# A change to a kernel

A Trainium2 kernel in raw Bass. Each change is traced through the code before it is run; then its result is given, and at the end why.

## The inputs

From the reference program:

~~~python
D_MODEL = 1024
BATCH = 1
SEQ = 256
DEPTH = 2
HEAD_DIM = 64
HEADS_PER_GROUP = 4
GROUP_WIDTH = HEADS_PER_GROUP * HEAD_DIM
N_MIXERS = 4
D_MIX = N_MIXERS * GROUP_WIDTH
MLA_Q_RANK = 192
MLA_KV_RANK = 128
MLA_NOPE_DIM = HEAD_DIM
MLA_ROPE_DIM = 32
MLA_V_DIM = HEAD_DIM
ROPE_THETA = 10000.0
Q_BLOCK = 128
MOBA_BLOCK = 256
MOBA_TOPK = 3
MOBA_Q_CHUNK = 32
CONV_WIDTH = 31
NUM_BUCKETS = 32
MAX_DISTANCE = 1024
NORM_EPS = 1e-6
COLS_MLA = MLA_Q_RANK + MLA_KV_RANK + MLA_ROPE_DIM
COLS_SB = 3 * GROUP_WIDTH
COLS_MOBA = 3 * GROUP_WIDTH
COLS_CONV = 2 * GROUP_WIDTH
COLS_GATE = D_MIX
D_IN_PROJ = COLS_MLA + COLS_SB + COLS_MOBA + COLS_CONV + COLS_GATE
SPLITS = [COLS_MLA, COLS_MLA + COLS_SB, COLS_MLA + COLS_SB + COLS_MOBA,
          COLS_MLA + COLS_SB + COLS_MOBA + COLS_CONV]
CHUNK = 64
N_MIXERS_2 = 2
GLA_HEADS = 4
GLA_DK = D_MODEL // 2
GLA_DV = D_MODEL
GLA_DK_HEAD = GLA_DK // GLA_HEADS
GLA_DV_HEAD = GLA_DV // GLA_HEADS
GLA_GATE_RANK = 16
MAX_REL = 128
def setup_inputs(seed=0):
    out = dict(first_inputs(seed))
    for name, value in second_inputs(seed + 1).items():
        if name != "x":
            out[name + "_2"] = value
    return out
def setup_inputs(seed=0):
    import zlib
    import numpy as np
    out = dict(_drawn_inputs(seed))
    spreads = {}
    factors = {'mla_q_norm_g': 5.222,
     'mla_kv_norm_g': 2.984,
     'conv_ln_b': 3.386,
     'gla_b_gk_2': 7.111,
     'gla_g_norm_2': 23.59,
     'att_b_in_2': 7.52,
     'att_rel_bias_2': 5.903}
    for name, (base, spread) in spreads.items():
        noise = np.random.default_rng([zlib.crc32(name.encode()), seed]).standard_normal(out[name].shape)
        drawn = base * np.exp(spread * noise) if base else spread * noise
        out[name] = __import__('jax').numpy.asarray(drawn.astype(out[name].dtype))
    for name, factor in factors.items():
        out[name] = (out[name] * factor).astype(out[name].dtype)
    return out
~~~

## The kernel

This version passes the check below. Parts that the changes do not touch are left out, as marked.

~~~python
from contextlib import ExitStack
import math
import concourse.bass as bass
from concourse import mybir
import numpy as np
F32 = mybir.dt.float32
U32 = mybir.dt.uint32
I32 = mybir.dt.int32
ALU = mybir.AluOpType
ACT = mybir.ActivationFunctionType
P = 128
S = 256
NT = S // P
D = 1024
KC = D // P
DEPTH = 2
EPS = 1e-6
ROOT_GUESS = 0x5F3759DF
H = 4
# ... lines 20 to 29 left out
UNIT = 2048
SLOTS = 6
# ... lines 32 to 39 left out
(U_MLA0, U_MLA1, U_CA, U_CG, U_BQ, U_BK, U_V0, U_V1, U_CQ, U_CK, U_G0, U_G1, U_G2, U_G3,
 U_O0, U_O1, U_O2, U_O3) = W_AT
# ... lines 42 to 52 left out
ALPHA = (2.0 * DEPTH) ** 0.25
LN_EPS = 1e-5
ATT_H = 16
GROUPS = 16
B_ADA, B_LNG, B_LNB, B_GN, B_QK = 0, 64, 88, 112, 120
NCOLB = 136
ARENA = 21104
AG = 9
NG = 16 + AG
N_GLA = DEPTH * U1
N_FF0 = N_GLA + NG
# ... lines 64 to 74 stand in the diff
        self.sem, self.per = sem, per
    def at(self, layer, k):
        return layer * self.per + k if self.per else k
class Chain:
    def __init__(self, eng, sem):
        self.eng, self.sem, self.n = eng, sem, 0
    def do(self, ins):
        ins.then_inc(self.sem, 1)
        self.n += 1
    def pass_waits(self):
        self.eng.sem_inc(self.sem, 1)
        self.n += 1
    def sync(self, back=0):
        self.eng.wait_ge(self.sem, self.n - back)
def build(nc, x, units, cols, small, post_g, consts, onehot, rel_bias, ccol, crow_in, colb_in, ada_rows,
          ln_rows, low_in, gk_in, att_line, v_row, out):
    with ExitStack() as ctx:
# ... lines 92 to 97 left out
        psum = ctx.enter_context(nc.psum_tensor("bank", [P, 8 * 512], F32))
        bank = [psum[:, 512 * i:512 * (i + 1)] for i in range(8)]
        G, A = bank[:4], bank[4:]
# ... lines 101 to 106 left out
        raw = sb("raw", [P, SLOTS, UNIT])
        xt = sb("xt", [P, NT, D])
# ... lines 109 to 111 left out
        yT = sb("yT", [P, KC, S])
        ada = sb("ada", [P, 2 * D])
        acc = sb("acc", [P, DEPTH, 4 * KC])
# ... lines 115 to 143 left out
        bst = sb("bst", [P, NT, 12])
        bag = sb("bag", [P, NT, 2])
        eps, eps_x = sb("eps", [P, 1]), sb("eps_x", [P, 1])
        pre = sb("pre", [P, DEPTH, KC])
        ssx, ssy, ybias, yneg = sb("ssx", [P, NT]), sb("ssy", [P, 2 * NT]), sb("ybias", [P, NT]), sb("yneg", [P, NT])
        root, neg, inv, err, rst = (sb(n, [P, NT]) for n in ("root", "neg", "inv", "err", "rst"))
# ... lines 150 to 193 left out
        at = views()
        at(NCOL + NSMALL + D + H * S)
        mu_cn, ct_qn = at(NT * MLA_IN + NT * (QR + KVR)), at(3 * S + NT * H * QD)
        OUT_W = DEPTH * [[[lbeta[:, 0:D], nl[:, 0:D], flat3(qT), flat3(kT)],
                 [flat4(qkB), flat4(qkC), mu_cn[:, 0:D], ct_qn[:, 0:D]]]]
        OUT_D = DEPTH * [[[b.rearrange("p (k n) -> p k n", k=2) for b in (
# ... lines 200 to 202 left out
        OUT_S = [ct_qn[:, D:D + 512], flat4(kn)[:, 0:512], flat3(th), flat4(va)]
        view2 = views()
        gate_row = view2(3, D)
# ... lines 206 to 208 left out
        ytmp = view2(NT, D)
# ... lines 210 to 212 left out
        state = view3(3, H, S)
        la, las = (state[:, i].rearrange("p h s -> p (h s)").rearrange("p (t d) -> p t d", t=NT) for i in range(2))
        cum = state[:, 2]
        epos, eneg, eend = view3(H, S), view3(H, S), view3(H, S)
        qf, qb, kf, kb, ke = (view3(H, S) for _ in range(5))
        ken = view3(NT, H, P)
        vg = yT.rearrange("p k s -> p (k s)").rearrange("p (t d) -> p t d", t=NT)
        att = view3(H, NT, P)
# ... lines 221 to 236 left out
        used = [sem(f"used{i}") for i in range(SLOTS)]
# ... lines 238 to 242 left out
        act_step, dve_step = sem("act_step"), sem("dve_step")
# ... lines 244 to 288 left out
        modc_used, coef_ready, gate_used = event("modc_used", 2), event("coef_ready", 2), event("gate_used", 2)
        tp_ready = event("tp_ready", 4)
        y_part, eps_ready = sem("y_part"), sem("eps_ready")
        var_ready, root_ready = event("var_ready", NT), event("root_ready", NT)
# ... lines 293 to 299 left out
        og_psum, og_sq, og_ready, ogp_ready, yg_ready = (sem(n) for n in (
            "og_psum", "og_sq", "og_ready", "ogp_ready", "yg_ready"))
# ... lines 302 to 306 left out
        GATE_ROW = {(0, 0): 0, (0, 1): 1, (1, 0): 0, (1, 1): 2}
        wsum = yT[:].rearrange("p a b -> p (a b)").rearrange("p (i n) -> p i n", i=4)
        wsum_last = gateT[:].rearrange("p a b -> p (a b)").rearrange("p (i n) -> p i n", i=4)
        usum = [b[:].rearrange("p a b -> p (a b)").rearrange("p (i k n) -> p i k n", i=4, k=4) for b in (ytmp, gateT)]
        SB = G + A[1:4]
        OUT_PARTS = ((0, slice(0, D)), (1, slice(0, 512)), (1, slice(512, D)))
# ... lines 313 to 315 left out
        asum = [b.rearrange("p (i k n) -> p i k n", i=4, k=4) for b in (
            arena[:, stay:stay + UNIT], gateT[:].rearrange("p a b -> p (a b)"), ytmp[:].rearrange("p a b -> p (a b)"))]
# ... lines 318 to 322 left out
        MIX_SUMS = [four(flat((ytmp, gateT)[u % 2])) for u in range(7)]
        MIX_SUMS.append(four(state[:, 0:2].rearrange("p i h s -> p (i h s)")))
        MIX_BANKS = ((G[2], G[3]), (A[2], A[3]), (G[2], G[3]), (A[2], A[3]), (A[0], A[1]), (A[2], A[3]),
                     (G[0], G[1]), (G[2], G[3]))
        MIX_OUT = [[ke[:, 2 * u + c].rearrange("p (t n) -> p t n", t=NT) for c in range(2)] for u in range(2)]
        MIX_OUT += [[vg[:, :, S * u + c * P:S * u + (c + 1) * P] for c in range(2)] for u in range(4)]
        MIX_OUT += [[gateT[:, 2 * u + c].rearrange("p (t n) -> p t n", t=NT) for c in range(2)] for u in range(2)]
        mix_tmp = [b[:, 0:384].rearrange("p (i n) -> p i n", i=3) for b in (
            ken.rearrange("p t h d -> p (t h d)"), cum.rearrange("p h s -> p (h s)"))]
        msum_ready, mtsum_ready, mix_drained = (sem(n) for n in ("msum_ready", "mtsum_ready", "mix_drained"))
        w_gated, sum_ready, dev_ready = (sem(n) for n in ("w_gated", "sum_ready", "dev_ready"))
        sx, nmean = sb("sx", [P, 2 * NT]), sb("nmean", [P, NT])
# ... lines 335 to 341 stand in the diff
            eng.wait_ge(landed[n % SLOTS], 16 * (turns + n // SLOTS + 1))
        def wait_used(eng, turns, n):
            eng.wait_ge(used[n % SLOTS], turns + n // SLOTS + 1)
        N_UNITS = units.shape[0]
        block = ctx.enter_context(nc.Block())
        @block.sync
        def _(sp):
            sp.dma_start(cact[:], ccol).then_inc(ccol_in, 16)
            sp.dma_start(xt[:, 0, :], x[0, 0:P, :]).then_inc(x_in[0], 16)
            sp.dma_start(ident, consts[:, K_ID:K_ID + P]).then_inc(ident_in, 16)
            sp.dma_start(xt[:, 1, :], x[0, P:S, :]).then_inc(x_in[1], 16)
            for s in range(SLOTS):
                sp.dma_start(raw[:, s, :], units[s, :, :]).then_inc(landed[s], 16)
# ... lines 355 to 358 left out
            with sp.Fori(1, N_UNITS // SLOTS) as i:
                for s in range(SLOTS):
                    sp.wait_ge(used[s], i)
                    sp.dma_start(raw[:, s, :], units[i * SLOTS + s, :, :]).then_inc(landed[s], 16)
            for i, (t, c) in enumerate(OUT_PARTS):
                sp.wait_ge(xu_ready.sem, xu_ready.at(3, i + 1))
                sp.dma_start(out[0, t * P:(t + 1) * P, c], xt[:, t, c]).then_inc(y_out, 16)
            sp.wait_ge(y_out, 16 * len(OUT_PARTS))
        @block.gpsimd
        def _(pool):
            ch = Chain(pool, pool_step)
            pool.memset(zeros[:], 0.0).then_inc(zeros_ready, 1)
            pool.memset(eps[:], LN_EPS).then_inc(eps_ready, 1)
            pool.memset(eps_x[:], EPS).then_inc(eps_ready, 1)
            pool.memset(relb[:], 1.0).then_inc(ones_ready, 1)
            for l in range(DEPTH):
# ... lines 375 to 397 left out
            for l in range(1, DEPTH):
                layer_vectors(l)
            pool.wait_ge(x_new.sem, 2 * DEPTH + 2)
            pool.dma_start(gate_row[:].rearrange("p r d -> p (r d)"), ada_rows[:, 0:3 * D].to_broadcast([P, 3 * D])).then_inc(row_in, 16)
            pool.dma_start(ln_row[:].rearrange("p g d -> p (g d)"), ln_rows[0, :, :].to_broadcast([P, 2 * D])).then_inc(lnrow_in, 16)
            pool.memset(low[0:32, :], 1.0).then_inc(low_ones, 1)
            pool.memset(att[:], 0.0).then_inc(att_zero, 1)
# ... lines 405 to 409 left out
            pool.dma_start(gate_row[:, 0, :], ada_rows[:, 3 * D:].to_broadcast([P, D])).then_inc(row_in, 16)
            pool.dma_start(vrow[:], v_row.to_broadcast([P, D])).then_inc(line2_in, 16)
            def quad_weights(u):
                n = N_ATT + 3 + u
                w = raw[:, n % SLOTS, :].rearrange("p (k n) -> p k n", k=KC)
# ... lines 415 to 420 left out
                ch.do(pool.tensor_tensor(d[:, 2], a[0][0], a[1][0], ALU.subtract))
                ch.sync(1)
                ch.do(pool.tensor_tensor(d[:, 1], d[:, 0], a[0][0], ALU.subtract))
                ch.sync()
                pool.tensor_tensor(d[:, 3], a[0][1], d[:, 1], ALU.subtract).then_inc(asum_ready, 1)
# ... lines 426 to 457 left out
            pool.wait_ge(gate_used.sem, 4)
            n = N_FF1 + 2 * GROUPS - 1
            wait_landed(pool, 0, n)
            for c in range(2):
                w = raw[:, n % SLOTS, c * D:(c + 1) * D]
                pool.tensor_tensor(w, w, gate_row[:, GATE_ROW[1, 1], :], ALU.mult).then_inc(w_gated, 1)
        @block.scalar
        def _(act):
# ... lines 466 to 483 left out
            def x_square(l, t):
                act.wait_ge(x_new.sem, x_new.at(l, t + 1))
                ch.do(act.activation(nl[:, 0:D], xt[:, t, :], ACT.Square, accum_out=ssx[:, t:t + 1]))
# ... lines 487 to 507 left out
            def root_of(s, t):
                act.wait_ge(var_ready.sem, var_ready.at(s, t + 1))
                act.activation(root[:, t:t + 1], bag[:, t, 1:2], ACT.Sqrt, bias=eps[:]).then_inc(root_ready.sem, 1)
# ... lines 511 to 521 left out
            act.wait_ge(pre_in, 16 * DEPTH)
            layer_input(0, 0)
            for l in range(DEPTH):
# ... lines 525 to 650 left out
            act.activation(epos[:], cum[:], ACT.Exp).then_inc(decay_ready, 1)
            act.activation(eneg[:], cum[:], ACT.Exp, scale=-1.0).then_inc(decay_ready, 1)
# ... lines 653 to 658 left out
            for t in range(NT):
                act.activation(ken[:, t].rearrange("p h d -> p (h d)"), G[2 + t][:], ACT.Copy).then_inc(ken_ready, 1)
            def gates(g0):
                for g in (g0, g0 + 1):
# ... lines 663 to 666 left out
                    else:
                        wait_used(act, 0, N_GLA + GW_AT[8 + g])
# ... lines 669 to 671 left out
            for g in range(2):
                act.activation(state[:, 0, 2 * g:2 * g + 2, :], G[g][:], ACT.Copy).then_inc(st0_ready, 1)
# ... lines 674 to 722 left out
        def _(dve):
# ... lines 724 to 738 left out
            def row_unit(n, before, i, dst):
                wait_landed(dve, 0, n)
                for c in range(2):
# ... lines 742 to 752 left out
                    else:
                        ins.then_inc(used[n % SLOTS], 1)
            def column_unit(n, dst):
                wait_landed(dve, 0, n)
                ch.pass_waits()
                for c in range(2):
# ... lines 759 to 763 left out
                    else:
                        ins.then_inc(used[n % SLOTS], 1)
# ... lines 766 to 799 left out
            def head_max(h0, j, banks, bias, scale, again=False):
# ... lines 801 to 804 left out
                ch.pass_waits()
# ... lines 806 to 821 left out
            def coefficients(s):
                lay, i = s // 2, s % 2
                c = slice(16 * i, 16 * (i + 1))
                wait_used(dve, 0, (A_AT[A1 - 1], U1 + A_AT[A1 - 1], ADA_1[19], ADA_1[19])[s])
# ... lines 826 to 850 left out
            def x_scale(l, t):
# ... lines 852 to 854 left out
                dve.tensor_scalar(xs[:, t, :], xt[:, t, :], rst[:, t:t + 1], None, ALU.mult).then_inc(xs_ready.sem, 1)
# ... lines 856 to 871 left out
            def out_weights(l, half, part):
                u, w = OUT_UNITS[l][2 * half:2 * half + 2], OUT_W[l][half]
                b = [[raw[:, u[h] % SLOTS, k * D:(k + 1) * D] for h in range(2)] for k in range(2)]
                if part == 0:
                    ch.do(dve.tensor_tensor(w[0], b[0][1], b[0][0], ALU.subtract))
                    ch.sync()
                    dve.tensor_tensor(w[1], b[1][1], w[0], ALU.subtract).then_inc(ow_ready.sem, 2)
                elif part == 1:
                    dve.wait_ge(ow_ready.sem, ow_ready.at(l, 4 * half + 2))
                    dve.tensor_tensor(w[3], w[1], b[1][0], ALU.subtract).then_inc(ow_ready.sem, 1)
                else:
                    dve.tensor_tensor(w[2], b[1][1], b[0][1], ALU.subtract).then_inc(ow_ready.sem, 1)
            def out_inputs(l, half):
                d = OUT_D[l][half]
                a = [[yT[:, 4 * half + 2 * k:4 * half + 2 * k + 2, t * P:(t + 1) * P] for k in range(2)] for t in range(NT)]
                ch.do(dve.tensor_tensor(d[0], a[1][0], a[1][1], ALU.add))
                ch.do(dve.tensor_tensor(d[2], a[0][0], a[1][0], ALU.subtract))
                ch.sync(1)
                ch.do(dve.tensor_tensor(d[1], d[0], a[0][0], ALU.subtract))
                ch.sync()
                dve.tensor_tensor(d[3], a[0][1], d[1], ALU.subtract).then_inc(oi_ready.sem, 1)
            def out_sum(l, k, dst, a, b):
                dve.wait_ge(op_ready.sem, op_ready.at(l, k))
                if b is None:
                    ch.do(dve.tensor_copy(dst, a))
                else:
                    ch.do(dve.tensor_tensor(dst, a, b, ALU.add))
                ch.sync()
            def out_told(l, k, i, a, b, op=ALU.add):
                dve.wait_ge(op_ready.sem, op_ready.at(l, k))
# ... lines 902 to 906 left out
            dve.wait_ge(pre_in, 16 * DEPTH)
            for l in range(DEPTH):
# ... lines 909 to 1004 left out
                for j in range(2 * H):
# ... lines 1006 to 1028 left out
                    if j == 1:
# ... lines 1030 to 1033 left out
                        ch.pass_waits()
# ... lines 1035 to 1037 left out
                        dve.tensor_scalar(ms[:, 0:2], bag[:, :, 1], EPS, None, ALU.add).then_inc(ms_ready.sem, 1)
                    if j == 3:
                        inv_root(2 * l + 2, 2)
                        for t in range(NT):
                            dve.tensor_scalar(cnat[:, t, :], G[2][:, t * GW:(t + 1) * GW], bag[:, t, 0:1],
                                              rs[:, t:t + 1], ALU.subtract, ALU.mult).then_inc(cnat_ready.sem, 1)
# ... lines 1044 to 1060 left out
                s0, s1, s2, s3 = OUT_S
# ... lines 1062 to 1082 left out
            def gate_rows(lay):
                dve.wait_ge(row_in, 16 * (lay + 1))
                for r, (g, h, b) in enumerate(zip((0, 0, 1, 1), (0, 1, 0, 1), ROWB[lay])):
                    dve.wait_ge(modr_psum.sem, modr_psum.at(lay, 1 + r // 3))
                    row = gate_row[:, GATE_ROW[lay, g], h * 512:(h + 1) * 512]
                    ins = dve.scalar_tensor_tensor(row, b[:], 1.0, row, ALU.add, ALU.add)
                    if r % 2:
                        ins.then_inc(gate_used.sem, 1)
                    else:
                        ch.do(ins)
            def ada_unit_1(n, idx):
                part, i = idx // 4, idx % 4
                if part in (2, 5):
                    row_unit(n, ADA_1[idx - 1], i, ada[:, part // 3 * D:(part // 3 + 1) * D])
                else:
                    m = (0, 1, 3, 4).index(part)
                    column_unit(n, acc[:, 1, m * KC + 2 * i:m * KC + 2 * i + 2])
# ... lines 1100 to 1109 left out
            def residual(s, t):
# ... lines 1111 to 1121 left out
                ch.pass_waits()
                dve.bn_aggr(bag[:, t, :], bst[:, t, :]).then_inc(var_ready.sem, 1)
                dve.wait_ge(var_ready.sem, var_ready.at(s, t + 1))
# ... lines 1125 to 1134 left out
            def normed(s, t):
                inv_root_of(s, t)
                dve.tensor_scalar(xs[:, t, :], xt[:, t, :], bag[:, t, 0:1], rst[:, t:t + 1], ALU.subtract,
                                  ALU.mult).then_inc(xn_ready.sem, 1)
            def boundary(s, y_waits):
                dve.wait_ge(gate_used.sem, gate_used.at(s // 2, s % 2 + 1))
                if s == 2:
                    dve.wait_ge(xu_ready.sem, xu_ready.at(s - 1, 1))
                for h in range(2):
                    gated(s, 0, h, y_waits[h])
                residual(s, 0)
                if s % 2:
                    gated(s, 1, 0, y_waits[2])
                normed(s, 0)
                for h in range(s % 2, 2):
                    gated(s, 1, h, y_waits[2 + h])
                residual(s, 1)
                normed(s, 1)
            def last_boundary(y_waits):
                def residual_sum(t):
                    for h in range(2):
                        c = slice(h * 512, (h + 1) * 512)
                        y_waits[2 * t + h]()
                        ch.pass_waits()
                        ch.do(dve.tensor_tensor_reduce(out=xt[:, t, c], in0=G[2 * h + t][:], in1=xt[:, t, c], scale=1.0,
# ... lines 1160 to 1165 left out
                def scaled(t):
                    for u, c in OUT_PARTS:
                        if u == t:
                            ch.do(dve.scalar_tensor_tensor(xs[:, t, c], xt[:, t, c], nmean[:, t:t + 1], ln_row[:, 0, c],
                                                           ALU.add, ALU.mult))
                def finished(t):
                    o = slice(t, t + 1)
                    dve.wait_ge(dev_ready, t + 1)
                    ch.do(dve.tensor_scalar(neg[:, o], ssx[:, o], -0.5 / D, -0.5 * LN_EPS, ALU.mult, ALU.add))
                    inv_root_of(3, t)
                    for u, c in OUT_PARTS:
                        if u == t:
                            dve.scalar_tensor_tensor(xt[:, t, c], xs[:, t, c], rst[:, o], ln_row[:, 1, c], ALU.mult,
# ... lines 1179 to 1186 left out
            def y_told(s, n):
                return [lambda k=k: dve.wait_ge(y_part, Y_BASE[s] + k + 1) for k in range(n)]
            def y_used(*units):
                return [lambda n=n: wait_used(dve, 0, n) for n in units]
            def x_piece(s, i):
# ... lines 1192 to 1195 left out
                if i < 2:
                    ch.do(dve.tensor_tensor(xt[:, t, :], xs[:, t, :], ln_row[:, 0, :], ALU.mult))
                else:
                    if t == 0:
                        ch.sync()
                    ins = dve.tensor_tensor(xt[:, t, :], xt[:, t, :], ln_row[:, 1, :], ALU.add)
# ... lines 1202 to 1211 left out
            def token_sums(s, tsum, told):
# ... lines 1213 to 1215 left out
                ch.do(dve.tensor_tensor(tsum[:, 0], b[0][1], b[0][0], ALU.subtract))
                ch.do(dve.tensor_tensor(tsum[:, 2], b[1][1], b[0][1], ALU.subtract))
                ch.sync(1)
                ch.do(dve.tensor_tensor(tsum[:, 1], b[1][1], tsum[:, 0], ALU.subtract))
                ch.sync()
                dve.tensor_tensor(tsum[:, 3], b[1][0], tsum[:, 1], ALU.subtract).then_inc(told, 1)
            def up_sums(n, g):
                w = raw[:, n % SLOTS, :].rearrange("p (k n) -> p k n", k=KC)
# ... lines 1224 to 1227 left out
                ch.do(dve.tensor_tensor(u[:, 2], a[0][0], a[1][0], ALU.subtract))
                ch.sync(1)
                ch.do(dve.tensor_tensor(u[:, 1], u[:, 0], a[0][0], ALU.subtract))
                ch.sync()
                dve.tensor_tensor(u[:, 3], a[0][1], u[:, 1], ALU.subtract).then_inc(usum_ready.sem, 1)
# ... lines 1233 to 1248 left out
            def hidden_sums(s, g, k):
# ... lines 1250 to 1252 left out
                ch.do(dve.tensor_tensor(hsum[:, k, 2], a[0][0], a[1][0], ALU.subtract))
                ch.sync(1)
                ch.do(dve.tensor_tensor(hsum[:, k, 1], hsum[:, k, 0], a[0][0], ALU.subtract))
                ch.sync()
                dve.tensor_tensor(hsum[:, k, 3], a[0][1], hsum[:, k, 1], ALU.subtract).then_inc(hsum_ready.sem, 1)
            def weight_sums(n, w=wsum):
                b = [[raw[:, n % SLOTS, c * D + h * 512:c * D + (h + 1) * 512] for h in range(2)] for c in range(2)]
                wait_landed(dve, 0, n)
                ch.do(dve.tensor_tensor(w[:, 0], b[0][1], b[0][0], ALU.subtract))
                ch.do(dve.tensor_tensor(w[:, 2], b[1][1], b[0][1], ALU.subtract))
                ch.sync(1)
                ch.do(dve.tensor_tensor(w[:, 1], b[1][1], w[:, 0], ALU.subtract))
                ch.sync()
                dve.tensor_tensor(w[:, 3], w[:, 1], b[1][0], ALU.subtract).then_inc(wsum_ready.sem, 1)
            def seven_sums(last):
                p = [b[:] for b in SB]
                c = [[ytmp[:, t, h * 512:(h + 1) * 512] for h in range(2)] for t in range(NT)]
# ... lines 1270 to 1280 left out
                ch.do(dve.tensor_tensor(c[1][0], c[1][0], p[3], ALU.subtract))
                ch.sync(2)
                dve.tensor_tensor(c[0][1], c[0][1], p[2], ALU.add).then_inc(seven_ready.sem, 1)
            def half_residual(s, h):
                lay, g = s // 2, s % 2
                c = slice(h * 512, (h + 1) * 512)
                dve.wait_ge(seven_ready.sem, seven_ready.at(lay, 1))
                for t in range(NT):
                    ch.do(dve.tensor_tensor(ytmp[:, t, c], ytmp[:, t, c], gate_row[:, GATE_ROW[lay, g], c], ALU.mult))
                for t in range(NT):
                    ch.sync(1)
                    ch.do(dve.scalar_tensor_tensor(xt[:, t, c], xt[:, t, c], ALPHA, ytmp[:, t, c], ALU.mult, ALU.add))
                ch.sync()
            def groups(s, n0, per):
# ... lines 1295 to 1298 left out
                for g in range(SEVEN - 1):
# ... lines 1300 to 1310 left out
                    if per == 9:
                        ada_unit_1(ADA_1[AG + g], AG + g)
                if per == 9:
                    ada_unit_1(ADA_1[AG + SEVEN - 1], AG + SEVEN - 1)
                    coefficients(2)
                    coefficients(3)
                dve.wait_ge(gate_used.sem, gate_used.at(lay, 2))
# ... lines 1318 to 1324 left out
            def mixer_weights(u):
                n = N_GLA + GW_AT[2 + u]
                w = raw[:, n % SLOTS, :].rearrange("p (k n) -> p k n", k=KC)
# ... lines 1328 to 1330 left out
                if u >= 2:
                    wait_used(dve, 0, N_GLA + GW_AT[u])
                ch.do(dve.tensor_tensor(d[:, 0], a[1][0], a[1][1], ALU.add))
                ch.do(dve.tensor_tensor(d[:, 2], a[0][0], a[1][0], ALU.subtract))
                ch.sync(1)
                ch.do(dve.tensor_tensor(d[:, 1], d[:, 0], a[0][0], ALU.subtract))
                ch.sync()
                dve.tensor_tensor(d[:, 3], a[0][1], d[:, 1], ALU.subtract).then_inc(msum_ready, 1)
            def mixer_sums(u):
                b = [x[:].rearrange("p (i n) -> p i n", i=4) for x in MIX_BANKS[u]]
                c, o = mix_tmp[u // 3 > 0], MIX_OUT[u]
                wait_used(dve, 0, N_GLA + GW_AT[2 + u])
# ... lines 1343 to 1360 left out
            ada_unit_1(ADA_1[0], 0)
            dve.wait_ge(las_ready, 1)
            for t in range(NT):
                dve.scalar_tensor_tensor(la[:, t, :], A[t][:], 0.0, las[:, t, :], ALU.min, ALU.subtract).then_inc(la_ready, 1)
            ada_unit_1(ADA_1[1], 1)
# ... lines 1366 to 1369 left out
            for i in range(2):
                dve.wait_ge(decay_ready, 18 if i else 2)
                for g in range(2):
                    b, c = G[g][:].rearrange("p (h s) -> p h s", h=2), slice(2 * g, 2 * g + 2)
                    if i == 0:
                        for dst, e in ((qf, epos), (qb, eneg)):
                            dve.scalar_tensor_tensor(dst[:, c, :], b, GLA_SCALE, e[:, c, :], ALU.mult, ALU.mult).then_inc(qkm_ready, 1)
                    else:
                        for dst, e in ((kf, eneg), (kb, epos)):
                            dve.tensor_tensor(dst[:, c, :], ke[:, c, :], e[:, c, :], ALU.mult).then_inc(qkm_ready, 1)
                        dve.wait_ge(qkm_ready, 6 + 3 * g)
                        dve.tensor_tensor(ke[:, c, :], ke[:, c, :], eend[:, c, :], ALU.mult).then_inc(qkm_ready, 1)
# ... lines 1382 to 1386 left out
            ada_unit_1(ADA_1[2], 2)
# ... lines 1388 to 1391 left out
            ada_unit_1(ADA_1[3], 3)
# ... lines 1393 to 1395 left out
            for t in range(NT):
                dve.wait_ge(attp_ready, t + 1)
                for i, m in enumerate((lower, upper)):
                    if i:
                        dve.wait_ge(att_ready, 2 * t + 1)
                    dve.copy_predicated(att[:, :, t, :], m.unsqueeze(1).to_broadcast([P, H, P]),
                                        A[2 * t + i][:].rearrange("p (h q) -> p h q", h=H)).then_inc(att_ready, 1)
            for c, (b0, b1) in ((1, G[2:4]), (2, G[0:2])):
                dve.wait_ge(stp_ready, c + 1)
                if c == 1:
                    dve.wait_ge(st0_ready, 2)
                else:
                    dve.wait_ge(st_ready, H)
                for h in range(H):
                    e = (c + 1) * CHUNK - 1
                    dve.scalar_tensor_tensor(state[:, c, h, :], state[:, c - 1, h, :], epos[:, h, e:e + 1],
                                             (b0, b1)[h // 2][:, (h % 2) * S:(h % 2 + 1) * S], ALU.mult,
# ... lines 1413 to 1418 stand in the diff
            for t in range(NT):
# ... lines 1420 to 1435 stand in the diff
            stage_tiles(2)
            token_sums(2, tsum, quad_tsum)
            def quad_sums(u, c):
                b = [x[:].rearrange("p (i n) -> p i n", i=4) for x in QUAD_BANKS[u % 3]]
                wait_used(dve, 0, N_ATT + 3 + u)
                ch.do(dve.tensor_copy(c[:, 6], b[0][:, 0]))
                ch.sync()
                ch.do(dve.tensor_tensor(c[:, 0:5:4], c[:, 6:7].to_broadcast([P, 2, P]), b[0][:, 1:3], ALU.add))
                ch.sync()
                ch.do(dve.tensor_tensor(c[:, 5], c[:, 4], b[0][:, 3], ALU.add))
# ... lines 1446 to 1470 left out
            def four_heads(qd, more=True):
# ... lines 1472 to 1495 left out
                dve.tensor_scalar(yT[:, 2 * qd:2 * qd + 2, :], G[3][:].rearrange("p (c s) -> p c s", c=2), 1.0, None,
# ... lines 1497 to 1506 left out
            boundary(2, y_told(2, 2) + y_used(N_FF1 - 2, N_FF1 - 1))
            stage_tiles(3)
            groups(3, N_FF1, 6)
            last_boundary(y_told(3, 3) + y_used(N_FF1 + 2 * GROUPS - 1))
        @block.tensor
        def _(pe):
            def unit_t(turns, n, act_t, b):
                s = n % SLOTS
                wait_landed(pe, turns, n)
                for c in range(2):
                    for k in range(KC):
                        mm = pe.matmul(b[:, c * S:(c + 1) * S], raw[:, s, k * 256 + c * P:k * 256 + (c + 1) * P],
                                       act_t[:, k, :], start=(k == 0), stop=(k == KC - 1))
                mm.then_inc(used[s], 1)
            def unit_n(turns, n, act_t, banks, half, width=512):
                s = n % SLOTS
                wait_landed(pe, turns, n)
                for t in range(NT):
                    for k in range(4):
                        mm = pe.matmul(banks[t][:, 0:width], act_t[:, 4 * half + k, t * P:(t + 1) * P],
                                       raw[:, s, k * 512:k * 512 + width],
                                       start=(half == 0 and k == 0), stop=(half == 1 and k == 3))
                mm.then_inc(used[s], 1)
# ... lines 1530 to 1559 left out
            def first_units(l, t):
                for half, u in enumerate((U_MLA0, U_MLA1)):
                    wait_landed(pe, T1 * l, u)
                    for k in range(4):
                        if t == 1 and half == 1:
                            pe.wait_ge(ht_dve.sem, ht_dve.at(l, k + 1))
                        else:
                            pe.wait_ge(ht_act.sem, ht_act.at(l, 8 * t + 4 * half + k + 1))
                        mm = pe.matmul(A[t][:, 0:MLA_IN], hT[:, 4 * half + k, t * P:(t + 1) * P],
                                       raw[:, u % SLOTS, k * 512:k * 512 + MLA_IN],
# ... lines 1570 to 1576 stand in the diff
                b = [[[raw[:, u[h] % SLOTS, (2 * k + c) * 512:(2 * k + c + 1) * 512] for c in range(2)]
                      for h in range(2)] for k in range(2)]
                x, y = ((a[0][0], b[0][0]), (a[0][1], b[1][0]), (d[3], b[1][1]), (a[1][1], w[3]), (d[0], w[0]),
                        (d[1], w[1]), (d[2], w[2]))[j]
                for c in range(2):
                    mm = pe.matmul(OUT_BANKS[l][j][:], x[c] if isinstance(x, list) else x[:, c],
                                   y[c] if isinstance(y, list) else y[:, 512 * c:512 * (c + 1)],
                                   start=half == 0 and c == 0, stop=half == 1 and c == 1)
                    if c == 0 and free is not None:
                        mm.then_inc(used[free % SLOTS], 1)
                if half == 1:
                    mm.then_inc(op_ready.sem, 1)
# ... lines 1589 to 1591 left out
            for l in range(DEPTH):
# ... lines 1593 to 1604 left out
                for t in range(NT):
                    c = slice(t * P, (t + 1) * P)
# ... lines 1607 to 1613 left out
                for t in range(NT):
                    c = slice(t * P, (t + 1) * P)
# ... lines 1616 to 1623 left out
                unit_n(T1 * l, U_V0, hT, G[0:2], 0)
                unit_n(T1 * l, U_V1, hT, G[0:2], 1)
                pe.wait_ge(qk_ready.sem, qk_ready.at(l, 2))
                pe.wait_ge(upc_ready.sem, upc_ready.at(l, 2))
                for h in range(H):
                    r = slice(HD * (h % 2), HD * (h % 2) + HD)
# ... lines 1630 to 1632 left out
                for h in range(H):
                    r = slice(HD * (h % 2), HD * (h % 2) + HD)
# ... lines 1635 to 1661 left out
                def head_scores(j):
# ... lines 1663 to 1665 left out
                    else:
                        r = slice(HD * (h % 2), HD * (h % 2) + HD)
                        scores(8 * l, j, A[1 + j % 2], qkC[r, 0, h // 2, :], qkC[r, 1, h // 2, :])
                def head_values(j):
# ... lines 1670 to 1672 left out
                    else:
                        c = slice(GW + h * HD, GW + (h + 1) * HD)
# ... lines 1675 to 1720 left out
                for u in (U_O0, U_O1):
                    wait_landed(pe, T1 * l, u)
                out_product(l, 0, 0)
                out_product(l, 0, 1)
# ... lines 1725 to 1731 left out
                pe.wait_ge(oi_ready.sem, oi_ready.at(l, 1))
                pe.wait_ge(ow_ready.sem, ow_ready.at(l, 3))
                out_product(l, 0, 5, U_O0)
                out_product(l, 0, 4)
                out_product(l, 0, 2)
                pe.wait_ge(y_ready.sem, y_ready.at(l, 5))
                for u in (U_O2, U_O3):
                    wait_landed(pe, T1 * l, u)
                pe.wait_ge(ow_ready.sem, ow_ready.at(l, 4))
                out_product(l, 1, 0, U_O1)
                out_product(l, 1, 1)
                pe.wait_ge(oi_ready.sem, oi_ready.at(l, 2))
                pe.wait_ge(ow_ready.sem, ow_ready.at(l, 8))
                out_product(l, 1, 5, U_O2)
                out_product(l, 1, 4)
                out_product(l, 1, 2)
                out_product(l, 0, 6, U_O3)
                out_product(l, 1, 6)
                out_product(l, 0, 3)
                out_product(l, 1, 3)
            def modulation(lay):
                wait_used(pe, 0, (U1 + A_AT[3], ADA_1[23])[lay])
# ... lines 1754 to 1771 left out
            def unit_tile(s, n, b, t, after=0):
                wait_landed(pe, 0, n)
                wait_tile(s, t, after)
                for c in range(2):
                    for k in range(KC):
                        if c == 0:
                            wait_tile(s, t, k)
                        mm = pe.matmul(b[:, c * S + t * P:c * S + (t + 1) * P],
                                       raw[:, n % SLOTS, k * 256 + c * P:k * 256 + (c + 1) * P],
                                       hT[:, k, t * P:(t + 1) * P], start=(k == 0), stop=(k == KC - 1))
                if t == NT - 1:
                    mm.then_inc(used[n % SLOTS], 1)
            def seven_products(s, n, g, part=None, stop=False, wsum=wsum):
                k = g % 3
                b = [[raw[:, n % SLOTS, c * D + h * 512:c * D + (h + 1) * 512] for h in range(2)] for c in range(2)]
# ... lines 1787 to 1794 left out
                if part != 0:
# ... lines 1796 to 1801 left out
                    product(3, a[1][1], wsum[:, 3]).then_inc(used[n % SLOTS], 1)
            def up_products(s, n, g, part):
                lay = s // 2
                w = raw[:, n % SLOTS, :].rearrange("p (k n) -> p k n", k=KC)
# ... lines 1806 to 1821 left out
                else:
# ... lines 1823 to 1825 left out
                    product(2, lambda k: u[:, 3, k], lambda k: hT[:, 4 + k, P:S]).then_inc(used[n % SLOTS], 1)
            def last_group(s, n):
# ... lines 1828 to 1830 left out
                for c in range(2):
                    if c == 1:
                        pe.wait_ge(bank_free.sem, bank_free.at(s // 2, 1))
                    for i in range(KC):
                        mm = pe.matmul(A[2 * c][:, 0:S], raw[:, n % SLOTS, i * 256 + c * P:i * 256 + (c + 1) * P],
                                       hT[:, i, :], start=(i == 0), stop=(i == KC - 1))
                    mm.then_inc((last_up.sem, used[n % SLOTS])[c], 1)
# ... lines 1838 to 1842 left out
                for t in range(NT):
                    for c in range(2):
                        pe.wait_ge(hid_ready.sem, hid_ready.at(s // 2, SEVEN + 1 + c))
                        for h in range(2):
                            mm = pe.matmul(G[2 * h + t][:], hid[:, k, c, t * P:(t + 1) * P],
                                           raw[:, n % SLOTS, c * D + h * 512:c * D + (h + 1) * 512], start=c == 0, stop=c == 1)
                            if c == 1 and 2 * t + h < 3:
                                mm.then_inc(y_part, 1)
                mm.then_inc(used[n % SLOTS], 1)
# ... lines 1852 to 1874 left out
            def mixer_unit(u, free=None):
                n = N_GLA + GW_AT[2 + u]
                w = raw[:, n % SLOTS, :].rearrange("p (k n) -> p k n", k=KC)
# ... lines 1878 to 1894 left out
                product(6, lambda k: a[:, 3, k], lambda k: hT[:, 4 + k, P:S]).then_inc(used[n % SLOTS], 1)
            for t in range(NT):
                pe.wait_ge(x_new.sem, x_new.at(DEPTH, t + 1))
                transposes(0, t, xt, UB[t])
                for w in range(2):
                    unit_tile(0, N_GLA + GW_AT[w], G[w], t, 3 + 4 * w if t == 0 else 0)
                if t == 0:
                    pe.wait_ge(ob_ready.sem, ob_ready.at(DEPTH - 1, 3))
# ... lines 1903 to 1909 left out
            pe.wait_ge(gate_used.sem, 2)
# ... lines 1911 to 1927 left out
            for t in range(NT):
                for h in range(H):
                    mm = pe.transpose(G[2 + t][:, h * P:(h + 1) * P], ke[:, h, t * P:(t + 1) * P], ident)
# ... lines 1931 to 1935 left out
            for t in range(NT):
                c = slice(t * P, (t + 1) * P)
                for i, (k, q) in enumerate(((kf, qf), (kb, qb))):
# ... lines 1939 to 1941 left out
            for c, b in ((0, G[0:2]), (1, G[2:4]), (2, G[0:2])):
# ... lines 1943 to 1946 left out
                r = slice(CHUNK * (c % 2), CHUNK * (c % 2) + CHUNK)
                for h in range(H):
                    mm = pe.matmul(b[h // 2][:, (h % 2) * S:(h % 2 + 1) * S], ken[r, c // 2, h, :],
# ... lines 1950 to 1952 left out
            for t in range(NT):
# ... lines 1954 to 1956 left out
                for h in range(H):
                    o = A[2 * t + h // 2][:, (h % 2) * S:(h % 2 + 1) * S]
                    if t > 0:
                        pe.matmul(o, att[:, h, t, :], vg[:, t, h * S:(h + 1) * S], start=True, stop=False)
                    for c in range(2 * t, 2 * t + 2):
                        r = slice(CHUNK * (c % 2), CHUNK * (c % 2) + CHUNK)
                        if t == 0:
                            mm = pe.matmul(o[r, :], att[:, h, t, r], vg[:, t, h * S:(h + 1) * S], start=True, stop=c == 0)
                        if c > 0:
                            mm = pe.matmul(o[r, :], qf[:, h, c * CHUNK:(c + 1) * CHUNK], state[:, c - 1, h, :],
                                           start=False, stop=True)
                mm.then_inc(og_psum, 1)
            for g in range(2, 4):
                unit_t(0, N_GLA + GW_AT[8 + g], hT, G[g])
            pe.wait_ge(og_ready, 8)
            for q in range(4):
                if q == 2:
                    pe.wait_ge(gate_ready, 4)
                for i in range(2):
                    for t in range(NT):
# ... lines 1977 to 1997 stand in the diff
            def value_tile(qd, t):
                n = N_ATT + 3 * qd + 2
                wait_landed(pe, 0, n)
                for k in range(KC):
                    mm = pe.matmul(G[2][:, t * GW:(t + 1) * GW], hT[:, k, t * P:(t + 1) * P],
                                   raw[:, n % SLOTS, k * GW:(k + 1) * GW], start=(k == 0), stop=(k == KC - 1))
                if t == NT - 1:
                    mm.then_inc(used[n % SLOTS], 1)
            def quad_unit(u):
                n = N_ATT + 3 + u
                w = raw[:, n % SLOTS, :].rearrange("p (k n) -> p k n", k=KC)
# ... lines 2009 to 2025 left out
                product(6, lambda k: a[:, 3, k], lambda k: hT[:, 4 + k, P:S]).then_inc(used[n % SLOTS], 1)
            def out_part(n, b, t, k0, k1, start=False, stop=False):
                for k in range(k0, k1):
                    mm = pe.matmul(b[:], yT[:, k, t * P:(t + 1) * P], raw[:, n % SLOTS, (k % 4) * 512:(k % 4 + 1) * 512],
# ... lines 2030 to 2047 left out
            def four_heads(qd, more=True):
# ... lines 2049 to 2054 left out
                else:
                    pe.wait_ge(quad_drained, 9)
                    pe.wait_ge(oq_ready.sem, 2)
                    unit_n(0, N_ATT + 12, yT, G[0:2], 0)
# ... lines 2059 to 2073 left out
                else:
# ... lines 2075 to 2081 left out
                    out_part(N_ATT + 14, G[0], 0, 6, 8, stop=True).then_inc(y_part, 1)
                    out_part(N_ATT + 15, G[2], 0, 4, 8, stop=True).then_inc(y_part, 1)
                    out_part(N_ATT + 13, G[3], 1, 0, 4, start=True).then_inc(used[(N_ATT + 13) % SLOTS], 1)
                    out_part(N_ATT + 14, G[1], 1, 6, 8, stop=True).then_inc(used[(N_ATT + 14) % SLOTS], 1)
                    out_part(N_ATT + 15, G[3], 1, 4, 8, stop=True).then_inc(used[(N_ATT + 15) % SLOTS], 1)
# ... lines 2087 to 2093 left out
            pe.wait_ge(gate_used.sem, 4)
# ... lines 2095 to 2145 left out
def lay_out(i):
# ... lines 2147 to 2152 left out
    for l in range(DEPTH):
# ... lines 2154 to 2167 left out
        cols.append(np.concatenate([
# ... lines 2169 to 2174 left out
        small.append(np.concatenate([
# ... lines 2176 to 2183 left out
    part = [None] * NG
    for n, u in zip(GW_AT + GA_AT, ws + ada1[:AG]):
        part[n] = u
    units += part
    for l in range(DEPTH):
# ... lines 2189 to 2191 left out
        units.append(f1[0])
        for g in range(1, SEVEN):
            units += [f1[g], f2[g - 1]]
            if l == 0:
                units.append(ada1[AG + g - 1])
        units.append(f2[SEVEN - 1])
        if l == 0:
            units.append(ada1[AG + SEVEN - 1])
# ... lines 2200 to 2205 left out
    b_ada, b_in = i["b_ada_2"].reshape(DEPTH, 6, D), i["att_b_in_2"][0].reshape(3, D)
    ln_g, ln_b = i["ln_g_2"].reshape(2 * DEPTH, D), i["ln_b_2"].reshape(2 * DEPTH, D)
# ... lines 2208 to 2223 left out
def kernel(**inputs):
# ... lines 2225 to 2228 left out
    args = [nc.dram_tensor(n, a.shape, F32, kind="ExternalInput").ap() for n, a in arrays.items()]
    args.append(nc.dram_tensor("out_dram", (1, S, D), F32, kind="ExternalOutput").ap())
    build(nc, *args)
    return run(nc, [arrays], core_ids=[0]).results[0]["out_dram"]
~~~

## The check

Each version is built for the chip and then run in the instruction-level simulator with its race detector on. The run must end, and the outputs must be finite and agree with the reference within bounds. A version can fail by a data race, a semaphore race, a deadlock, NaN or inf, wrong values, a read of memory that it has not written, or a refusal by the build. The simulator fills memory that was never written with NaN and refuses most reads of bytes that still belong to an earlier tile. The race detector takes semaphore waits and drains, with what follows from them, as order. Queue order serves between TensorE's matmuls and transposes, except in the row-tile case below; on another engine it does not order a compute instruction's write after an earlier compute instruction's read, whatever the distance. It also counts as data races, when nothing orders them, two engines on one PSUM bank and 32-partition quadrant, reads included; two matmuls from different row tiles of one tiling mode into one bank and quadrant; and two Pool instructions in which different Q7 cores both read or both write the same 16 partitions, the cores being counted from each operand's start partition. A wait on an engine's compute instruction covers its earlier compute instructions. Most reads of SBUF or PSUM bytes last written under another tensor's name are refused, padding included.

## Change 1, to the kernel above

~~~diff
--- before.py
+++ after.py
@@ -64,11 +64,11 @@
 N_ATT = N_FF0 + 2 * GROUPS + 15
 N_FF1 = N_ATT + 16
 SEVEN = GROUPS - 1
-GW_AT = [w + w // 2 for w in range(12)] + [NG - 4 + w for w in range(4)]
-GA_AT = [3 * a + 2 for a in range(6)] + [18 + a for a in range(AG - 6)]
+GW_AT = [w + w // 2 for w in range(12)] + [18 + w for w in range(4)]
+GA_AT = [3 * a + 2 for a in range(6)] + [22 + a for a in range(AG - 6)]
 ADA_1 = [N_GLA + n for n in GA_AT] + [N_FF0 + 3 + 3 * g for g in range(SEVEN - 1)] + [N_FF0 + 2 + 3 * (SEVEN - 1)]
 RE = 2 * DEPTH
-Y_BASE = (0, 2, 5, 7)
+Y_BASE = (0, 0, 3, 5)
 HE = 8 * DEPTH
 class Event:
     def __init__(self, sem, per):
@@ -335,7 +335,14 @@
         dump = tsum.rearrange("p i k n -> p (i k n)")[:, 0:D]
         ow_ready, oi_ready, op_ready, ob_ready = (event(*e) for e in (
             ("ow_ready", 8), ("oi_ready", 2), ("op_ready", 7), ("ob_ready", 4)))
-        OUT_UNITS = DEPTH * [(U_O0, U_O1, U_O2, U_O3)]
+        OUT_UNITS = DEPTH * [(U_O0, U_O1, U_O2, U_O3)] + [tuple(N_GLA + GW_AT[12 + w] for w in range(4))]
+        MIXER = DEPTH
+        row = lambda b: b.rearrange("p h s -> p (h s)")
+        two = lambda b: [b[:, i].rearrange("p (k n) -> p k n", k=2) for i in range(H)]
+        OUT_W.append([[row(kf), row(kb), row(qb), row(ke)],
+                      [row(eneg), row(eend), ken.rearrange("p t h d -> p (t h d)"), row(epos)]])
+        OUT_D.append([two(att.rearrange("p h t q -> p h (t q)")), two(qf)])
+        MIX_S = [state[:, i // 2, i % 2 * 2:i % 2 * 2 + 2].rearrange("p h s -> p (h s)") for i in range(4)]
         OUT_BLOCKS = ((0, 0), (0, 1), (1, 1), (1, 0))
         out_block = [gateT[:].rearrange("p a b -> p (a b)")[:, 512 * i:512 * (i + 1)] for i in range(4)]
         def wait_landed(eng, turns, n):
@@ -1413,6 +1420,10 @@
                                              ALU.add).then_inc(st_ready, 1)
             for a in (4, 5):
                 ada_unit_1(ADA_1[a], a)
+            for n in OUT_UNITS[MIXER][0:2]:
+                wait_landed(dve, 0, n)
+            out_weights(MIXER, 0, 0)
+            out_weights(MIXER, 0, 1)
             dve.wait_ge(og_sq, 8)
             dve.tensor_scalar(ms[:], ss[:], 1.0 / S, EPS, ALU.mult, ALU.add).then_inc(ms_ready.sem, 1)
             inv_root(RE + 1, 8)
@@ -1420,16 +1431,56 @@
                 for h in range(H):
                     dve.tensor_scalar(xs[:, t, h * S:(h + 1) * S], A[2 * t + h // 2][:, (h % 2) * S:(h % 2 + 1) * S],
                                       rs[:, 4 * t + h:4 * t + h + 1], None, ALU.mult).then_inc(og_ready, 1)
+            out_weights(MIXER, 0, 2)
+            for n in OUT_UNITS[MIXER][2:4]:
+                wait_landed(dve, 0, n)
+            out_weights(MIXER, 1, 0)
             for q in range(4):
                 dve.wait_ge(ogp_ready, q + 1)
                 for i in range(2):
                     c = 2 * q + i
                     dve.scalar_tensor_tensor(yT[:, c, :], G[q][:, i * S:(i + 1) * S], colb[:, B_GN + c:B_GN + c + 1],
                                              gateT[:, c, :], ALU.mult, ALU.mult).then_inc(yg_ready, 1)
-            for a in (6, 7, 8):
+                if q % 2:
+                    dve.wait_ge(yg_ready, 2 * q + 2)
+                    out_inputs(MIXER, q // 2)
+            out_weights(MIXER, 1, 1)
+            out_weights(MIXER, 1, 2)
+            for a in (6, 7):
                 ada_unit_1(ADA_1[a], a)
+            def mixer_block(k, told, a, b, op=ALU.add):
+                t, h = OUT_BLOCKS[k]
+                c = slice(512 * h, 512 * (h + 1))
+                dve.wait_ge(op_ready.sem, op_ready.at(MIXER, told))
+                ch.do(dve.tensor_tensor(ytmp[:, t, c], a, b, op))
+                ch.sync()
+                ch.do(dve.tensor_tensor(ytmp[:, t, c], ytmp[:, t, c], gate_row[:, GATE_ROW[0, 0], c], ALU.mult))
+                ch.sync()
+                ch.do(dve.scalar_tensor_tensor(xt[:, t, c], xt[:, t, c], ALPHA, ytmp[:, t, c], ALU.mult, ALU.add))
+                ch.sync()
+                ch.do(dve.bn_stats(bst[:, t, 6 * h:6 * h + 6], xt[:, t, c]))
+            def mixer_variance(t):
+                ch.sync()
+                ch.pass_waits()
+                dve.bn_aggr(bag[:, t, :], bst[:, t, :]).then_inc(var_ready.sem, 1)
+                dve.wait_ge(var_ready.sem, var_ready.at(0, t + 1))
+                ch.do(dve.tensor_scalar(neg[:, t:t + 1], bag[:, t, 1:2], -0.5, -0.5 * LN_EPS, ALU.mult, ALU.add))
+            s0, s1, s2, s3 = MIX_S
+            dve.wait_ge(gate_used.sem, gate_used.at(0, 1))
+            out_sum(MIXER, 1, s0, A[0][:], None)
+            mixer_block(0, 2, s0, G[0][:])
+            out_sum(MIXER, 3, s1, s0, A[1][:])
+            out_sum(MIXER, 4, s3, s1, A[2][:])
+            mixer_block(1, 5, s3, G[1][:])
+            mixer_variance(0)
+            normed(0, 0)
+            out_sum(MIXER, 6, s2, s1, A[3][:])
+            mixer_block(2, 6, s2, A[2][:])
+            mixer_block(3, 7, s2, G[3][:], ALU.subtract)
+            mixer_variance(1)
+            normed(0, 1)
             up_sums(N_FF0 + 1, 1)
-            boundary(0, y_told(0, 2) + y_used(N_GLA + GW_AT[14], N_GLA + GW_AT[15]))
+            ada_unit_1(ADA_1[8], 8)
             stage_tiles(1)
             groups(1, N_FF0, 9)
             boundary(1, y_told(1, 3) + y_used(N_ATT - 1))
@@ -1570,7 +1621,7 @@
                                        start=(half == 0 and k == 0), stop=(half == 1 and k == 3))
                     if t == NT - 1:
                         mm.then_inc(used[u % SLOTS], 1)
-            OUT_BANKS = DEPTH * [(A[3], G[0], G[1], A[1], A[2], A[0], G[2])]
+            OUT_BANKS = DEPTH * [(A[3], G[0], G[1], A[1], A[2], A[0], G[2]), (A[0], G[0], G[1], G[3], A[2], A[1], A[3])]
             def out_product(l, half, j, free=None):
                 u, d, w = OUT_UNITS[l][2 * half:2 * half + 2], OUT_D[l][half], OUT_W[l][half]
                 a = [[[yT[:, 4 * half + 2 * k + c, t * P:(t + 1) * P] for c in range(2)] for k in range(2)] for t in range(NT)]
@@ -1977,21 +2028,32 @@
                         mm = pe.transpose(G[q][:, i * S + t * P:i * S + (t + 1) * P],
                                           xs[:, t, (2 * q + i) * P:(2 * q + i + 1) * P], ident)
                 mm.then_inc(ogp_ready, 1)
-            for w in range(2):
-                pe.wait_ge(yg_ready, 4 * w + 4)
-                unit_n(0, N_GLA + GW_AT[12 + w], yT, G[2 * w:2 * w + 2], 0)
-            n = N_GLA + GW_AT[14]
-            for i in range(2):
-                wait_landed(pe, 0, n + i)
-            for t in range(NT):
-                for h in range(2):
-                    for k in range(4):
-                        mm = pe.matmul(G[2 * h + t][:], yT[:, 4 + k, t * P:(t + 1) * P],
-                                       raw[:, (n + h) % SLOTS, k * 512:(k + 1) * 512], start=False, stop=k == 3)
-                    if t == 0:
-                        mm.then_inc(y_part, 1)
-                    else:
-                        mm.then_inc(used[(n + h) % SLOTS], 1)
+            pe.wait_ge(yg_ready, 4)
+            u = OUT_UNITS[MIXER]
+            for n in u[0:2]:
+                wait_landed(pe, 0, n)
+            out_product(MIXER, 0, 0)
+            out_product(MIXER, 0, 1)
+            pe.wait_ge(oi_ready.sem, oi_ready.at(MIXER, 1))
+            pe.wait_ge(ow_ready.sem, ow_ready.at(MIXER, 3))
+            out_product(MIXER, 0, 5, u[0])
+            out_product(MIXER, 0, 4)
+            out_product(MIXER, 0, 2)
+            for n in u[2:4]:
+                wait_landed(pe, 0, n)
+            pe.wait_ge(yg_ready, 8)
+            pe.wait_ge(ow_ready.sem, ow_ready.at(MIXER, 4))
+            out_product(MIXER, 1, 0, u[1])
+            out_product(MIXER, 1, 1)
+            pe.wait_ge(oi_ready.sem, oi_ready.at(MIXER, 2))
+            pe.wait_ge(ow_ready.sem, ow_ready.at(MIXER, 8))
+            out_product(MIXER, 1, 5, u[2])
+            out_product(MIXER, 1, 4)
+            out_product(MIXER, 1, 2)
+            out_product(MIXER, 0, 6, u[3])
+            out_product(MIXER, 1, 6)
+            out_product(MIXER, 0, 3)
+            out_product(MIXER, 1, 3)
             pe.wait_ge(zeros_ready, 1)
             net(1, N_FF0, 9)
             modulation(1)
~~~

### Trace

1. Hunks in order.
 - `GW_AT`/`GA_AT` renumber units of the GLA part, and `Y_BASE` is rebased.
 - `OUT_UNITS`, `OUT_W`, `OUT_D` gain entry `MIXER` = 2 over kf, kb, qb, ke, eneg, eend, ken, epos, att, qf. `MIX_S` lies over state 0 and 1.
 - DVE gets `out_weights` before `og_sq`, then more weight and input sums, `mixer_block` and `mixer_variance` in place of `boundary(0)`. `up_sums` and ada unit 8 move.
 - `OUT_BANKS` gains A0, G0, G1, G3, A2, A1, A3.
 - PE replaces `unit_n` and the two-step `G` accumulation by fourteen `out_product` calls. Two `y_part` increments go.

2. Unit numbers. NG = 25. `GW_AT` is 0,1,3,4,6,7,9,10,12,13,15,16 and then 18,19,20,21; `GA_AT` is 2,5,8,11,14,17 and then 22,23,24. All 25 places are filled once, and `part[n] = u` follows the same lists.

3. `Y_BASE`. The removed block gave 2 increments. Boundary 1 takes three (`y_told(1, 3)`), boundary 2 takes two and the last takes three, so the bases are 0, 3, 5. They agree.

4. Can the ring deadlock? DVE waits for 18 and 19 before `og_sq`. They need uses of 12 and 13, the gate units g = 0, 1. PE prints only `range(2, 4)` after the og products; the place of g = 0, 1 is left out, but nothing printed puts it behind the new DVE wait. Units 20 and 21 need 14 (ada 4, already consumed) and 15 (`unit_t` g = 2), which PE issues before `wait_ge(og_ready, 8)`. DVE waits for them after its eight og_ready increments. Units 22 and 23 need 16 and 17; 24 needs 18, freed by product (0,5). N_FF0+1 (place 26) needs 20, freed by (1,5). DVE waits for it after `op_ready` 7. No circle appears here.

5. Are slots freed too soon? Unit 18 is read by products 0 and 1 on PE and by DVE parts 0 and 1. It is freed after `ow_ready.at(MIXER, 3)`, hence after part 1. Unit 19 is freed at (1,0), behind ow 4 and behind (0,2). Unit 20 is freed at (1,5), behind ow 8. Unit 21 is freed at (0,6), behind ow 8 and behind (1,2), its last PE reader. The Trainium skill ("TensorE: Matmul & The Clock Gate") states that matmuls complete in program order, so a later increment covers earlier readers.

6. Semaphore bases. Each layer gives ow 2+1+1 twice = 8, oi 2, op 7, so `MIXER` starts at 16, 4 and 14. DVE part 1 of half 1 waits for 16+6, reached after half 0's four and part 0's two. All ow increments come from one engine. The values meet.

7. Algebra. The operands are those of a Winograd product: P0..P6 = a00·b00, a01·b10, d3·b11, a11·w3, d0·w0, d1·w1, d2·w2. PE's half-1 order is 0,1,5,4,2,6,3, so told 1..7 are banks A0, G0, A1, A2, G1, A3, G3. DVE: s0 = P0; block (0,0) = s0+G0; s1 = s0+A1; s3 = s1+A2; block (0,1) = s3+G1; s2 = s1+A3; block (1,1) = s2+A2; block (1,0) = s2−G3. These are the right identities. Units 12 and 13 are the first K half with column halves 0 and 1, as the removed `unit_n(..., G[2 * w:2 * w + 2], 0)` shows, matching `b[k][h]`. Each instruction has at most one PSUM tensor.

8. Shapes. `row(kf)` is 4·256 = 1024; ken is 2·4·128 = 1024. `two` gives [P,2,128] pieces, so `d[i][:, c]` is a 128-column stationary operand. `MIX_S` pieces are 512 wide.

9. Lifetimes before `og_sq`. Part 0 writes kf and kb, part 1 writes ke. PE's score reads of kf and kb are covered by `wait_ge(attp_ready, t + 1)` at t = 1. PE's transposes of ke precede the products behind `stp_ready` 3, which DVE waited for. DVE's own earlier reads need more than queue order. They carry `qkm_ready` increments, and PE needs those results before the products whose completion DVE waited on; PE's exact waits are left out. ACT's Square output for the og sums is also left out, so whether it dumps into kf, kb or ke cannot be shown.

10. Later lifetimes. att, qf and state are read by the og products, and `og_sq` 8 follows `og_psum`. DVE's read of epos carries `st_ready`, which the og products consume; epos is written only in part 1 of half 1. eneg, eend, ken and qb had their last readers before. `out_inputs` reads yT after the self-waits yg 4 and yg 8.

11. PSUM on PE. A0 is first written behind `og_ready` 8, when the normalising reads are over and ACT's squares were already waited for by DVE. G0 and G1 come behind yg 4, G3 behind yg 8. A1, A2 and A3 are free like A0. Each bank holds one group, opened at half 0 c 0 and closed at half 1 c 1. The has_written rule of "PSUM — Partial Sum Buffer" is that two groups open at once in one bank and quadrant cannot both use `first_mm`, and that holds.

12. Does the next net collide? `normed(0, 0)` releases tile 0 while A3, A2 and G3 still await DVE. The old code left G1 and G3 unread at that point. The banks that `net` and its transposes use for tile 0, and the value of `UB`, are left out. Writing A2 or A3 there would be a race. The new bank list leaves A0, A1, G0, G1 and G2 free at that moment and differs deliberately from the layers' list, but no printed line closes this.

13. Normalisation. Both halves of `bst` are behind `ch.sync()` before `bn_aggr`. `var_ready` gets one increment per tile, which matches `root_of`. neg has the form shown in `finished`. ytmp and xt use gate row 0 and ALPHA in the form of `half_residual`, and `gate_used.at(0, 1)` is awaited. xs is overwritten after `ogp_ready` 4.

14. Moved work. `up_sums(N_FF0 + 1, 1)` formerly ran beside `boundary(0)`, which writes ytmp, so its target should be gateT. It now follows all yg reads and op 7. Ada unit 8 keeps its order after unit 7, and its consumption at place 24 blocks only N_FF0+5 and the loads behind it.

15. Weighing. Counts, ring, slots, algebra and visible lifetimes close. What remains is tile-0 banks against A2/A3 (step 12) and ACT's dump (step 9), both possible data races on unprinted lines. The riskiest new access that does close is the early overwrite of kf and kb, closed by `dve.wait_ge(attp_ready, t + 1)`. The forecast is that the version will pass, with a data race as the main alternative.

Verdict before the run: it passes the check (chance of passing: 69 in 100).

### Result

The version failed with a data race.

~~~text
PsumBankConflict: PSUM bank conflict (core 0): DVE READ(bank) and the earlier PE WRITE(bank) both use PSUM bank 7, partitions 0-31, and nothing orders them: the earlier instruction is PE instruction #718 and engine DVE is only synchronized with PE instructions through #707.
Prior Instruction I-5090 :  PE Matmult out=[dt.float32@bank_set+3584:[[4096, 128], [1, 512]]] in=[dt.float32@arena_set+3921:[[21104, 128], [1, 512]], dt.float32@arena_set+10129:[[21104, 128], [1, 128]]] start_tensor_calc=False stop_tensor_calc=False tile_size=(128, 128) tile_position=(0, 0) 
Current Instruction I-2003 : DVE TensorCopy wait:S[op_ready]>=8 out=[dt.float32@arena_set+6289:[[21104, 128], [1, 512]]] in=[dt.float32@bank_set+3584:[[4096, 128], [1, 512]]]  update:S[dve_step]++1
~~~

## Trying a fix

`op_ready` has seven counts a layer, so the DVE copy's wait for 8 is `op_ready.at(1, 1)`: layer 1 reading product 0, likely on left-out lines, from bank 7, `A[3]`. PE #718 writes that bank with both operands in the arena, neither start nor stop. The change put the mixer's tuple inside the brackets that `DEPTH` multiplies, so `OUT_BANKS` is layer, mixer, layer, mixer. Layer 1 therefore sends product 0 to `A[0]` and product 6 to `A[3]`. If #707 ends `out_product(1, 1, 0)`, the pairs for products 1, 5, 4, 2 and half 0's 6 fill #708 to #717, and #718 opens half 1's product 6. `OUT_BANKS[MIXER]` is wrong as well. The repair must keep the layers' tuple for indices 0 and 1 and append the mixer's once; `OUT_UNITS` already has that form.

~~~diff
--- before.py
+++ after.py
@@ -1622,5 +1622,5 @@
                     if t == NT - 1:
                         mm.then_inc(used[u % SLOTS], 1)
-            OUT_BANKS = DEPTH * [(A[3], G[0], G[1], A[1], A[2], A[0], G[2]), (A[0], G[0], G[1], G[3], A[2], A[1], A[3])]
+            OUT_BANKS = DEPTH * [(A[3], G[0], G[1], A[1], A[2], A[0], G[2])] + [(A[0], G[0], G[1], G[3], A[2], A[1], A[3])]
             def out_product(l, half, j, free=None):
                 u, d, w = OUT_UNITS[l][2 * half:2 * half + 2], OUT_D[l][half], OUT_W[l][half]
~~~

Index 1 again gives the layers' banks, which layer 1's DVE reads expect, and index 2 gives the banks that `mixer_block` and its sums name. No count or space changes. The run stopped in layer 1, so the whole mixer part is still untested. The open risks are the next net's tile 0 writing `A[2]` or `A[3]` before DVE has read them, and a left-out ACT output over `kf`, `kb` or `ke`. The printed waits otherwise close, so a pass is more likely. Chance of passing: 72 in 100.

The patched version failed with a data race.

~~~text
PsumBankConflict: PSUM bank conflict (core 0): PE WRITE(bank) and the earlier DVE READ(bank) both use PSUM bank 7, partitions 0-31, and nothing orders them: the earlier instruction is DVE instruction #819 and engine PE is only synchronized with DVE instructions through #818. Two engines may not access one 2048-byte PSUM bank within the same 32-partition quadrant at the same time, reads included and whether or not their bytes overlap (here partitions 0-127 on DVE and 0-127 on PE): the bank is one single-ported RAM per partition and the hardware does not arbitrate. On trn2 the NEFF runs to completion and NRT reports TRAINIUM_NC_ERROR_TYPE_PSUM_COLLISION (NRT_EXEC_COMPLETED_WITH_ERR, code 1004), a colliding read can return corrupted data and a colliding Activation or DVE write is mostly dropped; measured for every pairing of a PE write, an Activation read or write and a DVE read or write in one block, clean across quadrants and across banks. Order the two with a semaphore wait, or put them on different banks. (neuron-cc's scheduler fences such pairs, in a pass concourse does not run; Ti
~~~

### A second try, on top of the first

The first fault is gone: layer 1 no longer stops the run, and the risk of the trace's step 12 now shows. A PE write and an earlier DVE read meet on bank 7, `A[3]`; PE is ordered only after DVE #818, one before the read #819. The message is cut and prints neither instruction. In the mixer, `normed(0, 0)` ends with the `xn_ready` increment, and the next DVE instruction is `out_sum(MIXER, 6, s2, s1, A[3][:])`. So #818 and #819 are likely these two, with PE's left-out tile-0 work writing the bank. `A[2]` and `G[3]` are read even later, by `mixer_block(2, ...)` and `mixer_block(3, ...)`. PE must learn of tile 0 after all three reads. Moving `normed(0, 0)` behind them needs no new semaphore and covers whichever bank the net takes.

~~~diff
--- before.py
+++ after.py
@@ -1474,8 +1474,8 @@
             mixer_block(1, 5, s3, G[1][:])
             mixer_variance(0)
-            normed(0, 0)
             out_sum(MIXER, 6, s2, s1, A[3][:])
             mixer_block(2, 6, s2, A[2][:])
             mixer_block(3, 7, s2, G[3][:], ALU.subtract)
+            normed(0, 0)
             mixer_variance(1)
             normed(0, 1)
~~~

All product banks are read before DVE signals tile 0, so PE work behind that signal cannot meet those reads. No count changes. The fourteen products wait for nothing that `normed` gives, so no circle arises, and tile 1's sums and statistics use their own slices. The risks are that #819 is another read, that the net writes a bank before its tile wait, or that a later fault is still hidden, in `up_sums` or ada unit 8. A pass is more likely than not. Chance of passing: 75 in 100.

The patched version passed the check.

The pass confirms both patches together in the simulator; the patched version was not run on a chip. That #818 and #819 are `normed(0, 0)` and the `A[3]` sum stays likely, a reading over left-out lines. "PE must learn of tile 0 after all three reads" is more than the message shows, which asks only for `A[3]`. The race is cured with more order than that: PE's work behind tile 0's signal now also comes after the reads of `A[2]` and `G[3]`.

## Why change 1 failed

The first rule is Python's: `DEPTH * [x, y]` repeats both entries. Before the change the list held one tuple, so every layer got the same banks. The second rule is that PE and DVE may not use one PSUM bank and quadrant without an order between them. Before the change, DVE had finished with all `A` banks at `og_ready` 8, and only `G[1]` and `G[3]` waited when `boundary(0)` released tile 0. The new products put unread sums in `A[2]` and `A[3]` at that release.

A chip would be harmed. "PSUM — Partial Sum Buffer" gives a hardware error and mostly wrong read data for TensorE and VectorE on one bank and quadrant together. In layer 1, even without overlap, the copy would take a bank that does not hold product 0.

The trace in hindsight. Step 1 went wrong: "`OUT_BANKS` gains A0, G0, G1, G3, A2, A1, A3" assumed an append and never expanded the list. Writing out indices 0, 1 and 2 shows both errors.

Step 7 took told banks A0 to G3 from the intended tuple. The real index 2 gives A3, G0, A0, A2, G1, G2, A1, which disagrees with the new DVE lines, so "These are the right identities" holds only for the intention. Step 11 rests on the same intended banks, and step 15's "Counts, ring, slots, algebra and visible lifetimes close" is false for the algebra. No step looked at layer 1's banks: its lines are unchanged, but its `OUT_BANKS[l][j]` changed.

Step 12 described the intended banks, and its doubt is very likely the second fault, which showed once the list was right. It deserved more weight: the old code had left no `A` bank unread at that release, and the new one leaves two. Step 9's doubt did not come true, since the patched version keeps the `kf`, `kb` and `ke` writes and passes.

To carry over. When a change extends a per-layer table built by list multiplication, write out the entry for every index, the old layers included, and match each producer's bank with its reader's. Then list the banks still unread at each signal that releases the other engine.
